# A change to a kernel

A Trainium2 kernel in Tile. Each change is traced through the code before it is run; then its result is given, and at the end why.

## The inputs

From the reference program:

~~~python
D_MODEL = 1024
BATCH = 1
SEQ = 512
DEPTH = 2
N_MIXERS = 2
NORM_EPS = 1e-6
D_RNN = 128 * round(4 * D_MODEL / (3 * 128))
LRU_BLOCKS = 16
LRU_BLOCK = D_RNN // LRU_BLOCKS
LRU_C = 8.0
CONV_WIDTH = 4
FOX_HEADS = 16
FOX_HEAD_DIM = D_MODEL // FOX_HEADS
QUERY_BLOCK = 128
PEER_HEADS = 8
PEER_KEYS = 128
PEER_EXPERTS = PEER_KEYS * PEER_KEYS
PEER_TOPK = 16
PEER_QDIM = 256
PEER_HALF = PEER_QDIM // 2
TOKEN_CHUNK = 128
kernel_name = 'hybrid_rglru_fox_peer_adaln'
~~~

The reference program's inputs, by name, type and shape:

~~~text
x: float32 [1, 512, 1024]
c: float32 [1, 1024]
l0_mix_norm_g: float32 [1024]
l0_mix_mod_w: float32 [1024, 3072]
l0_mix_mod_b: float32 [3072]
l0_lru_in_w: float32 [1024, 2816]
l0_lru_conv_w: float32 [4, 1408]
l0_lru_conv_b: float32 [1408]
l0_lru_ra_w: float32 [16, 88, 88]
l0_lru_ra_b: float32 [1408]
l0_lru_ri_w: float32 [16, 88, 88]
l0_lru_ri_b: float32 [1408]
l0_lru_lambda: float32 [1408]
l0_lru_out_w: float32 [1408, 1024]
l0_ffn_norm_g: float32 [1024]
l0_ffn_mod_w: float32 [1024, 3072]
l0_ffn_mod_b: float32 [3072]
l0_peer_q_w: float32 [1024, 2048]
l0_peer_subkey1: float32 [8, 128, 128]
l0_peer_subkey2: float32 [8, 128, 128]
l0_peer_u: float32 [16384, 1024]
l0_peer_v: float32 [16384, 1024]
l1_mix_norm_g: float32 [1024]
l1_mix_mod_w: float32 [1024, 3072]
l1_mix_mod_b: float32 [3072]
l1_fox_in_w: float32 [1024, 4112]
l1_fox_f_b: float32 [16]
l1_fox_q_norm_g: float32 [64]
l1_fox_k_norm_g: float32 [64]
l1_fox_out_w: float32 [1024, 1024]
l1_ffn_norm_g: float32 [1024]
l1_ffn_mod_w: float32 [1024, 3072]
l1_ffn_mod_b: float32 [3072]
l1_peer_q_w: float32 [1024, 2048]
l1_peer_subkey1: float32 [8, 128, 128]
l1_peer_subkey2: float32 [8, 128, 128]
l1_peer_u: float32 [16384, 1024]
l1_peer_v: float32 [16384, 1024]
~~~

## The kernel

This version passes the check below. Parts that the changes do not touch are left out, as marked.

~~~python
import itertools
import concourse.bass as bass
import concourse.tile as tile
from concourse import mybir
F32 = mybir.dt.float32
F32R = mybir.dt.float32r
BF = mybir.dt.bfloat16
F16 = mybir.dt.float16
I32 = mybir.dt.int32
U32 = mybir.dt.uint32
AF = mybir.ActivationFunctionType
OP = mybir.AluOpType
AX = mybir.AxisListType
PSUM = bass.MemoryType.PSUM
S = 512
D = 1024
TC = S // 128
KD = D // 128
DR = 1408
NR = DR // 128
EPS = 1e-6
# ... lines 22 to 28 stand in the diff
ROWN = [TOPK // (i + 1) for i in range(TOPK)]
ROWO = [sum(ROWN[:i]) for i in range(TOPK)]
NCAND = sum(ROWN)
NEG = -3.0e38
NFIRST = 68
XT = 32
EARLY = (4, 0, 0, 2, 0, 2, 2, 2)
NEARLY = sum(EARLY)
PUMP = (4.15, 1.35)
QROWS = 6
LAG = 2
AHEAD = 6
RX = 20
RS = 1.6
GP = ((54.4 + 1.3 * RX) * RS + 119.7 + 1.35 * (XT - RX)) / (NFIRST - 13)
GSCALE = 32768.0
M1 = 6
RING = 8
MB = 2
LP = 1.55
AT = 4
LAGR = 5
LAGP = 2
# ... lines 52 to 57 stand in the diff
    return tc.tile_pool(reuse_waits="tile", **kw)
def padded(pool, n, shape, dtype, **kw):
    size = 1
    for x in shape[1:]:
        size *= x
    t = pool.tile([shape[0], n + size], dtype, **kw)[:, n:]
    return t if len(shape) == 2 else t.rearrange("p (a b c) -> p a b c", b=shape[2], c=shape[3])
def bcast_rows(ap, n, length):
    return bass.AP(tensor=ap.tensor, offset=ap.offset, ap=[[0, n], [1, length]])
def setup(tc, ctx, g, x, c, out):
    nc = tc.nc
    g.tc, g.nc = tc, nc
    g.const = ctx.enter_context(pool(tc, name="const", bufs=1))
    g.hp = ctx.enter_context(pool(tc, name="hp", bufs=1))
    g.wraw = ctx.enter_context(pool(tc, name="wraw", bufs=2))
    g.wsp = ctx.enter_context(pool(tc, name="wsp", bufs=4))
    g.rows = ctx.enter_context(pool(tc, name="rows", bufs=1))
    g.small = ctx.enter_context(pool(tc, name="small", bufs=2))
    g.work = ctx.enter_context(pool(tc, name="work", bufs=2))
    g.dram = ctx.enter_context(pool(tc, name="dram", bufs=1, space=bass.MemoryType.DRAM))
    g.sc = g.const.tile([128, D], F32, name="sc")
    nc.sync.dma_start(g.sc, bcast_rows(c, 128, D))
    nc.scalar.activation(g.sc, g.sc, AF.Silu)
    xs = [g.dram.tile([S, D], F32, name=f"xs{i}") for i in range(3)]
    g.outs = [x[0], *xs, out[0]]
    g.xdram = x[0]
    ji = offsets(g, g.work)
    g.ident = g.const.tile([128, 128], F32, name="ident")
    nc.vector.tensor_scalar(g.ident, ji, 0.0, None, op0=OP.is_equal)
    g.identr = g.const.tile([128, 128], F32R, name="identr")
    nc.vector.tensor_copy(g.identr, g.ident)
    g.mhalf = g.const.tile([128, 1], F32, name="mhalf")
    nc.vector.memset(g.mhalf, -0.5)
    g.spare = g.const.tile([128, 48], F32, name="spare")
    g.order = range(TC)
    g.nw = None
def offsets(g, pool):
    ji = pool.tile([128, 128], I32, name="ji", tag="ji", bufs=1)
    g.nc.gpsimd.iota(ji, pattern=[[1, 128]], base=0, channel_multiplier=-1)
    return ji
def load_x(g, queue):
# ... lines 99 to 103 left out
def x_loads(g, queue):
# ... lines 105 to 108 left out
    for t in range(TC):
# ... lines 110 to 112 left out
        yield
def store_x(g, t, half=None):
    ds = slice(0, D) if half is None else slice(half * 512, half * 512 + 512)
# ... lines 116 to 122 left out
class Stream:
    def __init__(self, g, items, ahead=3):
        self.g, self.ahead = g, ahead
        self.blocks = [(i, b) for i in items for b in range(i[2])]
        self.raw, self.parts = None, []
# ... lines 128 to 135 left out
    def fetch(self):
        (src, shape, n), b = next(x for x in self.blocks[len(self.parts):] if x[1] == 0)
        self.loads += 1
        raw, bufs = self.g.wraw, 2
# ... lines 140 to 143 left out
    def fill(self, last):
        g, nc = self.g, self.g.nc
        last = min(last, len(self.blocks) - 1)
        while len(self.parts) <= last:
            (src, shape, n), b = self.blocks[len(self.parts)]
# ... lines 149 to 155 left out
            if src is self.folded:
                self.pin(nc.scalar.activation(hi, raw, AF.Copy))
                c = slice(32, 32 + FH)
                self.pin(nc.vector.tensor_sub(hi[:, :, c], raw[:, :, c], hi[:, :, :FH]))
                self.parts.append((hi,))
                continue
# ... lines 162 to 167 left out
            self.parts.append((hi, lo))
    def more(self, n):
        self.pin = self.g.tc.keep_in_program_order
        self.fill(len(self.parts) + n - 1)
        self.pin = lambda x: x
    def take(self, ahead=None):
        self.fill(self.n + (self.ahead if ahead is None else ahead))
        self.n += 1
        got, self.parts[self.n - 1] = self.parts[self.n - 1], None
        return got
def mod_gen(g, pool, mwT, sub, rows, bufs=2, pin=True, queue=None, ring=None, unit=1.2):
    nc = g.nc
    rows = list(rows)
    def load(r):
        wf = pool.tile([128, D], F32, name="mw", tag="gat", bufs=ring or bufs)
        (queue or nc.sync).dma_start(wf, mwT[r])
        return wf
    got = [load(r) for r in rows[:bufs]]
    yield 0.01
    for k, r in enumerate(rows):
        wf = got.pop(0)
        dot = g.small.tile([128, 1], F32, name="mdot", tag="mdot")
        i = nc.vector.scalar_tensor_tensor(wf, wf, 1.0, g.sc, op0=OP.mult, op1=OP.mult, accum_out=dot)
        if pin:
            g.tc.keep_in_program_order(i)
        if KD <= r < 2 * KD:
            nc.vector.tensor_scalar(dot, dot, sub.b[:, r:r + 1], 1.0, op0=OP.add, op1=OP.add)
# ... lines 195 to 199 left out
        yield unit
def mod_pool(g, pool, mwT, sub, rows, bufs):
    nc = g.nc
    V, A, P = nc.vector, nc.scalar, nc.gpsimd
    pin = g.tc.keep_in_program_order
    if any(KD <= r < 2 * KD for r in rows):
        bg = pool.tile([128, KD], F32, name="mbg", tag="mbg", bufs=1)
        V.scalar_tensor_tensor(bg, sub.b[:, KD:2 * KD], 1.0, sub.g, op0=OP.add, op1=OP.mult)
    def summed(r, wf):
        dot = pool.tile([128, 1], F32, name="qdot", tag="qdot", bufs=4)
        pin(A.activation(wf, wf, AF.Copy, accum_out=dot))
        if KD <= r < 2 * KD:
            A.activation(sub.cols[r], dot, AF.Identity, scale=sub.g[:, r - KD:r - KD + 1], bias=bg[:, r - KD:r - KD + 1])
        else:
            A.activation(sub.cols[r], dot, AF.Identity, bias=sub.b[:, r:r + 1])
    def load(r):
        wf = pool.tile([128, D], F32, name="mq", tag="mq", bufs=bufs)
        nc.sync.dma_start(wf, mwT[r])
        return wf
    got = [load(r) for r in rows[:bufs - LAG]]
    late = []
    yield
    for k, r in enumerate(rows):
        wf = got.pop(0)
        pin(P.tensor_tensor(wf, wf, g.sc, op=OP.mult))
        late.append((r, wf))
# ... lines 226 to 229 left out
        yield
    for x in late:
        summed(*x)
def later(credit):
    yield credit
# ... lines 235 to 238 left out
    ps = psum.tile([128, S], F32, name="pacc", tag="acc")
# ... lines 240 to 245 left out
    ps = psum.tile([128, 4, 128], F32, name="nat", tag=tag, bufs=bufs)
# ... lines 247 to 251 left out
def split(g, hi, lo, raw, eng=None):
    g.nc.scalar.activation(hi, raw, AF.Copy)
    (eng or g.nc.vector).tensor_sub(lo, raw, hi)
def norm_first(g, mwT, sub):
    tc, nc = g.tc, g.nc
    V, A, T = nc.vector, nc.scalar, nc.tensor
# ... lines 258 to 262 left out
    with pool(tc, name="mw0", bufs=10) as mw, pool(tc, name="nw", bufs=2) as nw, \
# ... lines 264 to 268 left out
        def loads():
# ... lines 270 to 277 left out
            for k in range(1, KD):
                fetch(KD + k)
                fetch(k)
                if k in (1, 3):
                    yield
                    g.stream.fetch()
            yield
# ... lines 285 to 287 left out
        V.scalar_tensor_tensor(bg, sub.b[:, KD:2 * KD], 1.0, sub.g, op0=OP.add, op1=OP.mult)
# ... lines 289 to 294 left out
        def dot(r):
            wf = rows.pop(r).rearrange("p a b -> p (a b)")
            d = nw.tile([128, 1], F32, name="dot", tag="dot", bufs=4)
            pin(V.scalar_tensor_tensor(wf, wf, 1.0, g.sc, op0=OP.mult, op1=OP.mult, accum_out=d))
            def column():
                if r < KD:
                    pin(A.activation(cols[r], d, AF.Identity, bias=sub.b[:, r:r + 1]))
                else:
                    k = r - KD
                    pin(A.activation(cols[r], d, AF.Identity, scale=sub.g[:, k:k + 1], bias=bg[:, k:k + 1]))
# ... lines 305 to 315 left out
        w, ps, hold = [], [], []
# ... lines 317 to 328 left out
        def finish(k):
            hk = nw.tile([128, S], F32, name="hk", tag="hk")
            pin(A.activation(hk, xt[k], AF.Identity, scale=cols[KD + k], bias=cols[k]))
# ... lines 332 to 355 left out
def normed_rows(g, nw, t, bufs=3):
    nc = g.nc
    V, A = nc.vector, nc.scalar
# ... lines 359 to 361 left out
    half = [slice(i * D // 2, (i + 1) * D // 2) for i in range(2)]
    for i in range(2):
        A.activation(xn[:, half[i]], X[:, half[i]], AF.Square, scale=D ** -0.5, accum_out=ss[:, i:i + 1])
    ms = nw.tile([128, 1], F32, name="ms", tag="ms")
    V.tensor_scalar(ms, ss[:, 0:1], ss[:, 1:2], EPS, op0=OP.add, op1=OP.add)
# ... lines 367 to 371 left out
def squares(g, t, i):
# ... lines 373 to 376 left out
    half = slice(i * D // 2, (i + 1) * D // 2)
    g.tc.keep_in_program_order(g.nc.scalar.activation(xn[:, half], g.X[t][:, half], AF.Square, scale=D ** -0.5,
                                                      accum_out=ss[:, i:i + 1]))
def root(g, t):
    _, ss, ms, rs = g.rown[t]
    pin = g.tc.keep_in_program_order
    pin(g.nc.vector.tensor_scalar(ms, ss[:, 0:1], ss[:, 1:2], EPS, op0=OP.add, op1=OP.add))
    pin(g.nc.gpsimd.tensor_tensor(rs, ms, g.mhalf, op=OP.pow))
def scaled(g, t):
    xn, rs = g.rown[t][0], g.rown[t][3]
    for i in range(2):
        half = slice(i * D // 2, (i + 1) * D // 2)
        g.tc.keep_in_program_order(g.nc.vector.tensor_scalar(xn[:, half], g.X[t][:, half], rs, None, op0=OP.mult))
def norm(g, cols, ffn):
    tc, nc = g.tc, g.nc
    V, A, T = nc.vector, nc.scalar, nc.tensor
# ... lines 393 to 395 left out
    with pool(tc, name="hw", bufs=2) as nw, pool(tc, name="nps1", bufs=1, space=PSUM) as psum:
        if ffn:
            tc.keep_in_program_order(A.activation(g.spare[:, 0:1], g.mhalf, AF.Gelu))
        def finish(k, src, cs, act):
            n = cs.stop - cs.start
            hk = nw.tile([128, n], F32, name="hk", tag=f"hk{n}")
            A.activation(hk.rearrange("p (t c) -> p t c", c=128), src, AF.Identity, scale=cols[KD + k], bias=cols[k])
# ... lines 403 to 407 left out
        def blocks(xn, parts):
            for k in range(KD):
                T.transpose(parts[k // 4][:, k % 4, :], xn[:, k * 128:(k + 1) * 128], g.ident)
        cs = slice(first * 128, first * 128 + (TC - 1) * 128)
# ... lines 412 to 434 left out
        yield h
        with pool(tc, name="npsb", bufs=1, space=PSUM) as psumb:
            b = [psumb.tile([128, 4, 128], F32, name=f"xb{i}") for i in range(2)]
            blocks(xn, b)
            yield
            for k in range(KD):
                finish(k, b[k // 4][:, k % 4, :].unsqueeze(1), slice(last * 128, last * 128 + 128), False)
            yield psumb.tile([128, S], F32, name="xc")
# ... lines 443 to 447 left out
    ps = [psum.tile([128, S], F32, name="pacc", tag="acc")[:, :n] for _ in range(m)]
# ... lines 449 to 461 left out
    ps = (psum.tile([128, S], F32, name="pacc", tag="acc") if bank is None else bank)[:, :n]
# ... lines 463 to 475 left out
def out_plan(src, nk):
    plan = []
    for half in range(2):
        k = 0
        while k < nk:
            n = 2 if k + 4 <= nk else 1
            m = min(2, nk - k)
            plan.append((src[half][:, k:k + n * m, :], (m, 512), n))
            k += n * m
    return plan
def out_proj(g, psum, y, nk, grow, bg, third):
    T = g.nc.tensor
    yhi, ylo = y
    load_x(g, g.nc.gpsimd)
    for half in range(2):
# ... lines 491 to 494 left out
        def products(t, w, k0, n):
            ts = slice(t * 128, (t + 1) * 128)
# ... lines 497 to 509 left out
        for t in range(TC):
# ... lines 511 to 514 left out
            add_gated(g, t, slice(half * 512, half * 512 + 512), acc[t], grow)()
# ... lines 516 to 531 left out
    def tile(self, *a, **k):
        self.n += 1
        return self.pools[(self.n - 1) % len(self.pools)].tile(*a, **k)
# ... lines 535 to 551 left out
def lru_plan(in_w, gates, out_w):
    plan = []
    for j in range(NR + 1):
        if j < NR:
            plan += [(in_w[j], (KD, 128), 2)]
        if j == NR or j and j % 2 == 0:
            plan += [(gates[o], (2, 3, 128), 1) for o in range(j - 2 + j % 2, j)]
    return plan + out_plan(out_w, NR)
def lru(g, h, head, conv, bias, lam, during, grow_fn, after):
    tc, nc = g.tc, g.nc
    V, A = nc.vector, nc.scalar
    with pool(tc, name="lruy", bufs=1) as ly:
# ... lines 564 to 566 left out
        with pool(tc, name="lru", bufs=1) as lp, pool(tc, name="lruw", bufs=2) as lw:
# ... lines 568 to 580 left out
            A.activation(th, az, AF.Tanh, scale=0.5)
            V.tensor_scalar(den, th, 3.0, None, op0=OP.add)
            V.reciprocal(den, den)
            V.tensor_scalar(u, th, -1.0, 1.0, op0=OP.mult, op1=OP.add)
# ... lines 585 to 594 left out
            with pool(tc, name="lps2", bufs=2, space=PSUM) as psum2:
# ... lines 596 to 599 left out
                def gates(chunks):
                    sg, T, m = {}, {}, {}
                    for o in chunks:
                        gh, gl = g.stream.take()
                        ins = [i for i in (o - 1, o, o + 1) if 0 <= i < NR]
                        for w in range(2):
# ... lines 606 to 611 left out
                            sg[o, w] = lw.tile([128, S], F32, name=f"sg{w}", tag=f"sg{w}")
                            A.activation(sg[o, w], ps, AF.Tanh, scale=0.5, bias=gb[:, w, o:o + 1])
                    for o in chunks:
                        r = sg[o, 0]
                        T[o] = lw.tile([128, S], F32, name="T", tag="T")
                        A.activation(T[o], r, AF.Tanh, scale=sp2[:, o:o + 1], bias=sp2[:, o:o + 1])
                        A.activation(r, r, AF.Exp, scale=sp4[:, o:o + 1], bias=sp4[:, o:o + 1])
                    for o in chunks:
                        m[o] = lw.tile([128, S], F32, name="m", tag="m")
                        tc.keep_in_program_order(A.activation(m[o], T[o], AF.Sqrt, scale=0.25))
                    for o in chunks:
                        a, i_ = sg[o, 0], sg[o, 1]
                        V.scalar_tensor_tensor(m[o], a, 1.0, m[o], op0=OP.add, op1=OP.mult)
                        V.scalar_tensor_tensor(i_, i_, 1.0, xc[o], op0=OP.add, op1=OP.mult)
                        V.tensor_mul(m[o], m[o], i_)
                        hs = T[o]
                        V.tensor_tensor_scan(hs, a, m[o], 0.0, op0=OP.mult, op1=OP.add)
                        V.tensor_mul(hs, hs, ge[o])
                        split(g, yhi[:, o, :], ylo[:, o, :], hs)
                for j in range(NR):
# ... lines 632 to 636 left out
                    A.activation(xc[j], ps, AF.Identity, scale=cv[:, j, 3:4], bias=cv[:, j, 4:5])
                    for k in (2, 1, 0):
                        V.scalar_tensor_tensor(xc[j], xp[:, k:k + S], cv[:, j, k:k + 1], xc[j],
                                               op0=OP.mult, op1=OP.add)
                    xh[j] = lw.tile([128, S], F32R, name="xh", tag="xh", bufs=4)
                    xl[j] = lw.tile([128, S], F32R, name="xl", tag="xl", bufs=4)
                    split(g, xh[j], xl[j], xc[j])
# ... lines 644 to 657 left out
def finish_mixer(g, y, nk, grow, after):
    with pool(g.tc, name="ysp", bufs=1) as yp, pool(g.tc, name="mw", bufs=2) as mw, \
# ... lines 660 to 663 left out
        for k in range(nk):
            split(g, yhi[:, k, :], ylo[:, k, :], y[:, k, :])
        out_proj(g, psum, (yhi, ylo), nk, grow, Background(*after(mw)), mw)
def atanh2(g, out, u, u2):
    V = g.nc.vector
    V.tensor_mul(u2, u, u)
    n = 8
    V.tensor_scalar(out, u2, 2.0 / (2 * n + 1), 2.0 / (2 * n - 1), op0=OP.mult, op1=OP.add)
    for k in range(n - 2, -1, -1):
        V.tensor_mul(out, out, u2)
        V.tensor_scalar(out, out, 2.0 / (2 * k + 1), None, op0=OP.add)
# ... lines 675 to 687 left out
def peer_plan(q_w, sk, uT, v):
    plan = []
    up = [(uT[c], (KD, 128), 2) for c in range(PK // 2)]
    for hd in range(PH):
        q = (q_w[hd], (KD, 128), 2)
        ups = [up[c // 2] for c in ups_after(hd)[::2]]
        plan += [q, (sk[hd], (2, 128), 1), *ups] if hd else [*ups, q, (sk[hd], (2, 128), 1)]
    down = [(v[c], (2, 512), 2) for c in range(PK // 2)]
    plan += [up[c // 2] for c in FIRST[NEARLY::2]]
    for k in range(-AHEAD // 2, PK // 2):
        if k >= 0:
            plan.append(down[k])
        if k + AHEAD // 2 < PK // 2 and not stored(k + AHEAD // 2):
            plan.append(up[k + AHEAD // 2])
    return plan
def peer(g, norm_fn, u, v, grow_fn, query_rows, nq, last_rows, nd, cost):
    tc, nc = g.tc, g.nc
    V, A, T = nc.vector, nc.scalar, nc.tensor
    ND = nd * 128
    NB = ND // 16
    NX = ND - XT
# ... lines 709 to 711 left out
    with pool(tc, name="pk", bufs=1) as pk:
# ... lines 713 to 724 left out
        def first_up(psum, c, ps=None):
# ... lines 726 to 729 left out
        done = proj_early(g, eps, h, 2, NX, lambda: next(steps))
        bank = next(steps)
        for i, c in enumerate(ups_after(0)):
            if i == 2:
                done.append(proj_t(g, None, h, NX, bank))
            first_up(eps, c, done[i] if i < 3 else None)
# ... lines 736 to 762 left out
        def search(hd):
# ... lines 764 to 767 left out
            for i in range(8):
                n = ROWN[i]
                V.tensor_tensor(cand[:, :, ROWO[i]:ROWO[i] + n], v2[:, :, 0:n],
                                v1[:, :, i:i + 1].to_broadcast([128, TC, n]), op=OP.add)
            V.tensor_tensor(cand[:, :, ROWO[8]:NCAND], v1[:, :, 8:16],
                            v2[:, :, 0:1].to_broadcast([128, TC, 8]), op=OP.add)
# ... lines 774 to 833 left out
        def fold(x, n, last):
            while n > 2:
                V.tensor_tensor(x[:, 0:n // 2, :], x[:, 0:n:2, :], x[:, 1:n:2, :], op=OP.add)
                n //= 2
            a, b = (x[:, i, :].rearrange("p (h k) -> p h k", h=PH) for i in range(2))
            V.tensor_tensor(last, a, b, op=OP.add)
        def route_half(t, q):
# ... lines 841 to 872 left out
            yield RS * (2.75, 3.4)[q]
# ... lines 874 to 879 left out
            yield RS * (2.5, 3.85)[q]
        def weights():
# ... lines 882 to 885 left out
            V.tensor_reduce(gs, ex, axis=AX.X, op=OP.add)
            V.reciprocal(gs, gs)
        def route(t):
            for q in range(2):
                yield from route_half(t, q)
# ... lines 891 to 896 left out
            if t >= nd - 1:
                ei = (pk if t >= nd else rt).tile([128, 128], I32, name="ei", tag="ei" if t >= nd else "back")
                V.scalar_tensor_tensor(ei, e[0], float(PK), e[1], op0=OP.mult, op1=OP.add)
                e.append(ei)
            yield RS * 1.1
        def looked_up(t, pu, pw, psum):
            pin = tc.keep_in_program_order
            gt, ei = routes[t][2:]
            own = slice(128 - XT, 128)
            def groups(to, of):
                for s in range(SG):
                    nc.gpsimd.dma_start(to[s * XT:(s + 1) * XT], of[own, s * XT:(s + 1) * XT])
# ... lines 909 to 912 left out
            def fetch(j):
                if j < RX:
# ... lines 915 to 918 left out
                    else:
                        if n == 0:
                            env["pair"] = pw.tile([128, 2, D], F32, name="two", tag=tag, bufs=3 if tag == "st" else 2)
                        r = env["pair"][:, n]
# ... lines 923 to 931 left out
            for s in range(SG - 1):
                nc.gpsimd.dma_start(hn[s * XT:(s + 1) * XT], hn[own])
            yield 0.1
            yield 0.1
            for j in range(XT):
                while len(rows) <= j:
# ... lines 938 to 940 left out
                    yield 0.1
# ... lines 942 to 946 left out
                yield 1.35 if "xr" in env else RS * 1.3
            A.activation(act, act, AF.Gelu)
            back = rt.tile([128, 128], F32, name="back", tag="back")
            for s in range(SG):
                nc.gpsimd.dma_start(back[own, s * XT:(s + 1) * XT], act[s * XT:(s + 1) * XT])
            yield 0.1
            V.tensor_mul(back[own], back[own], gt[own])
            most = rt.tile([128, 1], F32, name="mostc")
            V.memset(most, 1.0)
            V.tensor_reduce(most[own], back[own], axis=AX.X, op=OP.max, apply_absolute_value=True)
            V.tensor_scalar(most[own], most[own], 1.0e-30, None, op0=OP.max)
            inv = rt.tile([128, 1], F32, name="inv")
            V.reciprocal(inv[own], most[own])
            V.tensor_scalar(gt[own], back[own], inv[own], None, op0=OP.mult)
            V.tensor_copy(back, most.to_broadcast([128, 128]))
            env["back"] = back
        def most_of(psum):
# ... lines 964 to 966 left out
            yield 0.1
        def between_steps(main, side, credit):
            due = 0.0
            for x in main:
                yield x
                due += x
                while side and due > 0:
# ... lines 974 to 976 left out
                    else:
                        yield c
                        due -= credit[int("xr" in env)]
            if side:
                yield from side
        def dense_gates(t, pu, pw, psum, todo):
# ... lines 983 to 1002 left out
            yield 1.5
            def products(n, p2, pg):
                st = pw.tile([128, 128, 16], F32, name="st", tag="st", bufs=3)
                for q in range(4):
# ... lines 1007 to 1015 left out
                    A.activation(st[:, :, q * 4:q * 4 + 4], gps.rearrange("p t e -> p e t"), AF.Copy, scale=1.0 / GSCALE)
# ... lines 1017 to 1021 left out
            for b in range(8):
                bs = slice(b * 16, b * 16 + 16)
# ... lines 1024 to 1030 left out
                yield 2.4
                if todo:
                    products(*todo.pop())
                    yield 0.1
# ... lines 1035 to 1038 left out
                yield 2.3
# ... lines 1040 to 1042 left out
        def gathered(t, out):
# ... lines 1044 to 1054 left out
            for j in range(0, RING, 2):
                tc.keep_in_program_order(nc.gpsimd.tensor_copy(act[:, 127:128], env["gated"][:, 0, 0:1]))
                ahead += [fetch(u, j), fetch(u, j + 1)]
                yield 0.0
            for j in range(128):
# ... lines 1060 to 1064 left out
                yield 1.2
            A.activation(act, act, AF.Gelu)
            V.tensor_mul(act, act, gt)
            for j in range(128):
# ... lines 1069 to 1074 left out
                else:
                    i = V.scalar_tensor_tensor(acc, r, w, acc, op0=OP.mult, op1=OP.add)
                tc.keep_in_program_order(i)
                yield 1.2
            out.append(acc)
            if last_rows:
                yield from last_rows(env["gat"])
# ... lines 1082 to 1095 left out
        with pool(tc, name="ups", bufs=1, space=PSUM) as psum:
# ... lines 1097 to 1101 left out
            with pool(tc, name="pu", bufs=1) as pu, pool(tc, name="pw", bufs=2) as pw:
                todo = []
                order = (nd - 1, *range(nd - 1), *range(nd, TC))
                parts = [*[route(t) for t in order], *[dense_gates(t, pu, pw, psum, todo) for t in range(nd)]]
                bg = Background(parts[0], between_steps(itertools.chain(*parts[1:-1]), looked_up(nd - 1, pu, pw, psum), (RS * 1.85, 4.6)),
                                parts[-1], most_of(psum))
# ... lines 1108 to 1119 left out
        with pool(tc, name="vw", bufs=2) as vw, pool(tc, name="vps", bufs=2, space=PSUM) as psum:
# ... lines 1121 to 1144 left out
            def gated(c):
# ... lines 1146 to 1155 left out
                env["gated"] = wh
                return lambda: pin(V.tensor_sub(wl, at, wh))
            def expert_out(i, t, halves=(0, 1)):
                wh, wl, vh, vl = ready[i]
                ts = slice(t * 128, (t + 1) * 128)
# ... lines 1161 to 1171 left out
            gated(0)()
            low = gated(2)
            for i in range(0, PK - 4, 2):
# ... lines 1175 to 1178 left out
                for j in (i, i + 1):
# ... lines 1180 to 1183 left out
                    if j > i:
                        low = gated(j + 3) if j + 3 < PK else None
# ... lines 1186 to 1197 left out
            for t in range(TC - 1, -1, -1):
# ... lines 1199 to 1202 left out
                    scaled(g, 1)
                late = []
                for d in range(2):
                    ds = slice(d * 512, d * 512 + 512)
                    if t == 0 and not g.outs:
                        for i in last:
                            expert_out(i, t, (d,))
                    add = add_gated(g, t, ds, acc[t][d] if t < nd else rest[t - nd][0][:, ds], env["grow"])
                    if t:
                        add()
                        if g.outs:
                            squares(g, t, d)
                    else:
                        late.append(add)
                for d, add in enumerate(late):
                    add()
                    if not g.outs:
                        store_x(g, t, d)
                if not g.outs:
                    if t:
                        store_x(g, t)
                elif t:
                    if t < TC - 1:
                        scaled(g, t + 1)
                    root(g, t)
                    if t == 1:
                        g.stream.more(1)
            g.order = range(TC - 1, -1, -1)
def log_sigmoid(g, lp, z, n):
    V, A = g.nc.vector, g.nc.scalar
    a, b, c, d = (lp.tile([n, S], F32, name=f"ls{i}", tag=f"ls{i}") for i in range(4))
    A.activation(a, z, AF.Abs)
    A.activation(a, a, AF.Tanh, scale=0.5)
    V.tensor_scalar(b, a, 3.0, None, op0=OP.add)
    V.reciprocal(b, b)
    V.tensor_scalar(a, a, -1.0, 1.0, op0=OP.mult, op1=OP.add)
    V.tensor_mul(a, a, b)
    atanh2(g, c, a, b)
    V.tensor_scalar(d, z, 0.0, None, op0=OP.min)
    V.tensor_sub(d, d, c)
    return d
# ... lines 1244 to 1251 stand in the diff
    V, A, T = nc.vector, nc.scalar, nc.tensor
    cx = g.dram.tile([FH, 2, 4, S], F32R, name="cx")
    with pool(tc, name="foxy", bufs=1) as fy:
        y = fy.tile([128, KD, S], F32, name="y")
        eguard = pool(tc, name="eps", bufs=2, space=PSUM)
        eps = eguard.__enter__()
        order = list(g.order)
        with pool(tc, name="fox", bufs=1) as fp:
            steps = norm_fn()
            hhi, hlo = h = next(steps)
            vt = fp.tile([128, TC, D], F32, name="vt")
            def values(half, own, psum, ws, between=None):
                acc = {t: psum.tile([128, 512], F32, name="vacc", tag="vacc", bufs=2) for t in own}
                for i in range(KD // 2):
                    if len(ws) == i:
                        ws.append(g.stream.take(0))
                    whi, wlo = ws[i]
                    if between and i == 2:
                        between()
                    for k in (2 * i, 2 * i + 1):
                        for t in own:
                            ts = slice(t * 128, (t + 1) * 128)
                            T.matmul(acc[t], hhi[:, k, ts], whi[:, k % 2, :], start=(k == 0), stop=False)
                            T.matmul(acc[t], hhi[:, k, ts], wlo[:, k % 2, :], start=False, stop=False)
                            T.matmul(acc[t], hlo[:, k, ts], whi[:, k % 2, :], start=False, stop=(k == KD - 1))
                for t in own:
                    A.activation(vt[:, t, half * 512:half * 512 + 512], acc[t], AF.Copy, scale=0.5)
            ws = []
            values(0, order[:2], eps, ws, lambda: next(steps))
            for _ in steps:
                pass
            qgc = fp.tile([128, 1], F32, name="qgc")
            nc.sync.dma_start(qgc, qg)
            kgc = fp.tile([128, 1], F32, name="kgc")
            nc.sync.dma_start(kgc, kg)
            V.tensor_scalar(qgc, qgc, FE ** -0.5, None, op0=OP.mult)
            fbc = fp.tile([FH, 1], F32, name="fbc")
            nc.sync.dma_start(fbc, fb)
            sel = fp.tile([128, 128 + NU * 4 - 2], F32, name="sel")
            V.memset(sel, 0.0)
            for hd in range(2):
# ... lines 1293 to 1301 left out
            with pool(tc, name="foxf", bufs=1) as ff, \
# ... lines 1303 to 1305 left out
                wf, = g.stream.take()
                for k in range(KD):
                    for x in h:
                        T.matmul(ps, wf[:, k, :], x[:, k, :], start=(k == 0 and x is hhi), stop=(k == KD - 1 and x is hlo))
                z = ff.tile([FH, S], F32, name="z")
                A.activation(z, ps[32:32 + FH], AF.Copy)
                V.scalar_tensor_tensor(z, ps[:FH], fbc, z, op0=OP.add, op1=OP.add)
                lf = log_sigmoid(g, ff, z, FH)
                one = ff.tile([FH, S], F32, name="one")
                V.tensor_tensor(one, z, z, op=OP.is_equal)
                cum = ff.tile([FH, S], F32, name="cum")
                V.tensor_tensor_scan(cum, one, lf, 0.0, op0=OP.mult, op1=OP.add)
                oner = ff.tile([FH, S], F32R, name="oner")
                V.tensor_copy(oner, one)
                ch = ff.tile([FH, S], F32R, name="ch")
                cl = ff.tile([FH, S], F32R, name="cl")
                split(g, ch, cl, cum)
                nch = ff.tile([FH, S], F32R, name="nch")
                ncl = ff.tile([FH, S], F32R, name="ncl")
                V.tensor_scalar(nch, ch, -1.0, None, op0=OP.mult)
                V.tensor_scalar(ncl, cl, -1.0, None, op0=OP.mult)
                for side, rows in enumerate(((oner, oner, ch, cl), (nch, ncl, oner, oner))):
                    for i, r in enumerate(rows):
                        tc.keep_in_program_order(nc.gpsimd.dma_start(cx[:, side, i, :], r))
                for i in range(2):
                    for u in range(NU):
                        ps = psum.tile([128, 128], F32, name="selps", tag="selps", bufs=2)
                        T.transpose(ps, chosen(i, u), g.ident)
                        A.activation(selT[:, i, u, :], ps, AF.Copy)
                ws = []
                values(1, order[:2], eps, ws)
                values(1, order[2:], psum, ws)
            eguard.__exit__(None, None, None)
            with pool(tc, name="foxw", bufs=2) as fw, \
                    pool(tc, name="fps", bufs=2, space=PSUM) as psum:
                pin = tc.keep_in_program_order
                n = S // NU
                stacks, pending = {}, []
                count = {"chunk": 0, "slot": 0}
                def product(*a, **k):
                    pin(T.matmul(*a, **k))
                def soon(chunks, act, slot=0):
                    pending.append((count["chunk"] + chunks, slot, act))
                def proj(done):
                    whi, wlo = g.stream.take()
                    ps = psum.tile([128, S], F32, name="pacc", tag="acc")
                    for k in range(KD):
                        product(ps, whi[:, k, :], hhi[:, k, :], start=(k == 0), stop=False)
                        product(ps, whi[:, k, :], hlo[:, k, :], start=False, stop=False)
                        product(ps, wlo[:, k, :], hhi[:, k, :], start=False, stop=(k == KD - 1))
                        if k == KD - 1:
                            done(ps)
                        yield
                def early_gate(j):
# ... lines 1360 to 1372 stand in the diff
                        def done(ps):
                            sqs.append(fw.tile([128, S], F32, name="sq", tag="sq", bufs=2))
                            A.activation(sqs[i], ps, AF.Square)
                            raw.append(fw.tile([128, S], F32, name="raw", tag=f"raw{i}"))
                            A.activation(raw[i], ps, AF.Copy, scale=gc)
                            if i:
                                soon(SQL, squares)
                        return done
                    def squares():
                        ss = psum.tile([128, n], F32, name="ssq", tag="n", bufs=1)
                        for i, sq in enumerate(sqs):
                            for u in range(NU):
                                product(ss, chosen(i, u), sq[:, u * n:(u + 1) * n], start=(i == 0 and u == 0),
                                        stop=(i == 1 and u == NU - 1))
                        V.tensor_scalar(ss, ss, 1.0 / FE, EPS, op0=OP.mult, op1=OP.add)
                        V.reciprocal(ss, ss)
                        A.activation(ss, ss, AF.Sqrt)
                        root.extend(fw.tile([128, n], F32R, name=x, tag=x, bufs=1) for x in ("rh", "rl"))
                        split(g, *root, ss)
                        soon(lag, lambda: scaled_by(0))
                        soon(lag + 2, lambda: scaled_by(1))
                        soon(lag + 2, lambda: stacked(j, raw), (j - 1) * 8)
                    def scaled_by(i):
                        b = psum.tile([128, S], F32, name="rsb", tag="n", bufs=1)
                        for u in range(NU):
                            us = slice(u * n, (u + 1) * n)
                            product(b[:, us], selT[:, i, u, :], root[0], start=True, stop=False)
                            product(b[:, us], selT[:, i, u, :], root[1], start=False, stop=True)
                        V.tensor_mul(raw[i], raw[i], b)
                    for i, gc in enumerate((qgc, kgc)):
                        yield from proj(evicted(i, gc))
                def stacked(j, raw):
                    qn, kn = raw
                    stacks[j] = []
                    for par in range(2):
                        own = slice(par * 64, par * 64 + 64)
                        oth = slice(64 - par * 64, 128 - par * 64)
                        hd = j * 2 + par
                        qs = fw.tile([128, S], F32R, name="qs", tag="qs", bufs=4)
                        qx = fw.tile([68, S], F32R, name="qx", tag="qx", bufs=4)
                        A.activation(qs[own], qn[own], AF.Copy)
                        V.tensor_sub(qs[oth], qn[own], qs[own])
                        A.activation(qx[0:64], qn[own], AF.Copy)
                        nc.gpsimd.dma_start(qx[64:68], cx[hd, 0])
                        stacks[j].append([qs, qx])
                    for par in range(2):
                        own = slice(par * 64, par * 64 + 64)
                        oth = slice(64 - par * 64, 128 - par * 64)
                        hd = j * 2 + par
                        ks = fw.tile([128, S], F32R, name="ks", tag="ks", bufs=4)
                        kx = fw.tile([68, S], F32R, name="kx", tag="kx", bufs=4)
                        A.activation(ks[own], kn[own], AF.Copy)
                        A.activation(ks[oth], kn[own], AF.Copy)
                        V.tensor_sub(kx[0:64], kn[own], ks[own])
# ... lines 1427 to 1440 stand in the diff
                def due(every=False):
                    k = 0
                    while k < len(pending):
                        c, slot, act = pending[k]
                        if count["slot"] >= slot and (every or count["chunk"] >= c):
                            pending.pop(k)
                            act()
                        else:
                            k += 1
                def step(m=1):
                    for _ in range(m):
                        if live[0]:
                            live[0] = next(fill, 0) is None
                        count["chunk"] += 1
                        due()
                class Head:
                    pass
                def scores(x, qb):
                    if qb == 0:
                        x.pt = []
                    m = (qb + 1) * 128
                    qsl = slice(qb * 128, m)
                    qs, qx, ks, kx = stacks[x.j][x.par]
                    sc = psum.tile([128, S], F32, name="s", tag="s")
                    product(sc[:, :m], qs[:, qsl], ks[:, :m], start=True, stop=False)
                    product(sc[:, :m], qx[:, qsl], kx[:, :m], start=False, stop=True)
                    nm = fw.tile([128, 1], F32, name="nm", tag="nm", bufs=4)
                    V.tensor_tensor_reduce(out=sc[:, :m], in0=sc[:, :m], in1=mask[:, S - m:], scale=-1.0, scalar=-NEG,
                                           op0=OP.add, op1=OP.min, accum_out=nm)
                    p = fw.tile([128, S], F32, name="p", tag="p", bufs=3)
                    l = fw.tile([128, 1], F32, name="l", tag="l", bufs=4)
                    A.activation(p[:, :m], sc[:, :m], AF.Exp, bias=nm, scale=-1.0, accum_out=l)
                    V.reciprocal(l, l)
                    V.tensor_scalar(p[:, :m], p[:, :m], l, None, op0=OP.mult)
                    return p
                def turned(x, qb, p):
                    tp = psum.tile([128, TC, 128], F32, name="tp", tag="tp")
                    for kb in range(qb + 1):
                        pin(T.transpose(tp[:, kb, :], p[:, kb * 128:kb * 128 + 128], g.ident))
                    half = qb // 2
                    if qb == 2 * half:
                        x.pt.append([fw.tile([128, qb + 2, 256], F32R, name=f"{t}{half}", tag=f"{t}{half}", bufs=1)
                                     for t in ("pth", "ptl")])
                    pth, ptl = x.pt[half]
                    hsl = slice(qb % 2 * 128, qb % 2 * 128 + 128)
                    split(g, pth[:, :qb + 1, hsl], ptl[:, :qb + 1, hsl], tp[:, :qb + 1, :])
                def summed(x, half):
                    if half == 0:
                        x.o = psum.tile([128, S], F32, name="o", tag="o", bufs=1)
                    nk = 2 * half + 2
                    for kb in range(nk):
                        first = max(0, kb - 2 * half) * 128
                        v = x.vs[:, kb, 2 * x.par:2 * x.par + 2, :].rearrange("p a b -> p (a b)")
                        for w in x.pt[half]:
                            product(x.o[:, half * 256 + first:half * 256 + 256], v, w[:, kb, first:],
                                    start=(kb == 0 and w is x.pt[half][0]), stop=(kb == nk - 1 and w is x.pt[half][1]))
                    if half == 0:
                        return
# ... lines 1499 to 1511 stand in the diff
                while True:
                    i = count["slot"]
                    hd, qb = divmod(i, TC)
                    now = None
                    if i < slots:
                        x = Head()
                        x.j, x.par = divmod(hd, 2)
                        if qb == 0:
                            heads.append(x)
                        x = heads[-1]
                        now = (x, qb, scores(x, qb))
                    elif not pending and not live[0]:
                        break
                    at = (i - LAGP - LAGS) % TC, (i - LAGP - LAGS) // TC
                    if at[0] == 0 and 0 <= at[1] < 2 * KD:
                        x = heads[at[1]]
                        if x.par:
                            x.vs, x.vj = heads[at[1] - 1].vs, heads[at[1] - 1].vj
                        else:
                            x.vs = fw.tile([128, TC, 4, 64], F32R, name="vs", tag="vs", bufs=1)
                            x.vj = vt[:, :, x.j * 128:(x.j + 1) * 128]
                            split(g, x.vs[:, :, 0:4:3, :], x.vs[:, :, 1:3, :], x.vj.rearrange("p t (a b) -> p t a b", b=64))
                    pace += PACE
                    m = int(pace)
                    pace -= m
                    step(m - m // 2)
                    before.append(now)
                    was = before.pop(0) if len(before) > LAGP else None
                    if was:
                        turned(*was)
                    step(m // 2)
                    if at[0] in (1, 3) and 0 <= at[1] < 2 * KD:
                        summed(heads[at[1]], at[0] // 2)
                    count["slot"] += 1
                    due()
                    if i % 6 == 2:
                        bg.pump(1.2)
                    if i == slots - 8:
                        grow = grow_fn(psum)
                bg.finish()
        finish_mixer(g, y, KD, grow, after)
def model(tc, *aps):
    from contextlib import ExitStack
# ... lines 1555 to 1557 left out
    with ExitStack() as ctx:
        setup(tc, ctx, g, a["x"], a["c"], a["out"])
        mods = {p: Ctx() for p in subs}
        for p, m in mods.items():
            m.g = g.const.tile([128, KD], F32, name="gain_" + p)
            m.b = g.const.tile([128, 3 * KD], F32, name="bias_" + p)
            m.gate = g.const.tile([128, KD], F32, name="gate_" + p)
            m.cols = [g.const.tile([128, 1], F32, name=f"col_{p}{r}") for r in range(2 * KD)]
            m.cols += [m.gate[:, r:r + 1] for r in range(KD)]
# ... lines 1567 to 1572 left out
        gate = range(16, 24)
        every = (*first, *gate)
        def mod(p, pool, rows=(*first, *gate), bufs=2, queue=tc.nc.gpsimd, ring=None):
# ... lines 1576 to 1578 left out
        def grow(p):
            return lambda psum: row_of(g, psum, mods[p].gate, "grow")
# ... lines 1581 to 1584 left out
        g.stream = Stream(g, lru_plan(*arg("lru_", "in", "gates", "out"))
                          + peer_plan(*arg("l0_", "qw", "sk", "uT", "vp"))
                          + fox_plan(*arg("fox_", "qk", "v", "f", "og", "out"))
                          + peer_plan(*arg("l1_", "qw", "sk", "uT", "vp")))
# ... lines 1589 to 1593 left out
        lru(g, h, head, *arg("lru_", "conv", "bias", "lam"),
            lambda p: (mod("l0_mix", p, gate, MB), mod("l0_ffn", p, first, MB), mod("l1_mix", p, every[:AT], MB)),
            grow("l0_mix"), lambda p: ())
        peer(g, normed("l0_ffn"), flat("l0_u"), flat("l0_v"), grow("l0_ffn"),
             lambda p: (queried("l0_ffn", p, gate), queried("l1_mix", p, every[AT:])), 30 / 15, None, 3, PUMP)
        fox(g, normed("l1_mix"), *arg("fox_", "fb", "qg", "kg"), lambda p: (mod("l1_ffn", p, first[M1:], 1),),
            grow("l1_mix"), lambda p: (later(2.4), mod("l1_ffn", p, first[:M1], 4)))
        peer(g, normed("l1_ffn"), flat("l1_u"), flat("l1_v"), grow("l1_ffn"),
             lambda p: (queried("l1_ffn", p, gate),), 9 / 15, None, 3, PUMP)
        drop_x(g)
def layouts(inp):
# ... lines 1605 to 1628 left out
    for w, name in enumerate(("l0_lru_ra_w", "l0_lru_ri_w")):
        blk = f[name]
        n, b = blk.shape[0], blk.shape[1]
        full = np.zeros((DR, DR), np.float32)
        for i in range(n):
            full[i * b:(i + 1) * b, i * b:(i + 1) * b] = blk[i]
# ... lines 1635 to 1645 left out
    wf = np.zeros((D, 128), np.float32)
    wf[:, :FH] = wf[:, 32:32 + FH] = w[:, 3 * D:3 * D + FH]
    o["fox_f"] = blocks(wf)[0]
# ... lines 1649 to 1663 left out
NAMES = ["x", "c",
# ... lines 1665 to 1667 left out
         *(l + n for l in ("l0_", "l1_") for n in ("qw", "sk", "uT", "u", "v", "vp")),
         "out"]
def kernel(**inputs):
    import concourse.bacc as bacc
    from concourse.bass_utils import run_bass_kernel_spmd
# ... lines 1673 to 1681 left out
~~~

## The check

Each version is built for the chip and then run in the instruction-level simulator with its race detector on. The run must end, and the outputs must be finite and agree with the reference within bounds. A version can fail by a data race, a semaphore race, a deadlock, NaN or inf, wrong values, a read of memory that it has not written, or a refusal by the build. The simulator fills memory that was never written with NaN and refuses most reads of bytes that still belong to an earlier tile. Tile gives a tile its slot at its first write; tiles of one tag take their slots in the order in which the code first writes them, while other ready work may be reordered; a deadlock over slots is found when the kernel is built. The race detector takes semaphore waits and drains, with what follows from them, as order. Queue order serves between TensorE's matmuls and transposes, except in the row-tile case below; on another engine it does not order a compute instruction's write after an earlier compute instruction's read, whatever the distance. It also counts as data races, when nothing orders them, two engines on one PSUM bank and 32-partition quadrant, reads included; two matmuls from different row tiles of one tiling mode into one bank and quadrant; and two Pool instructions in which different Q7 cores both read or both write the same 16 partitions, the cores being counted from each operand's start partition. A wait on an engine's compute instruction covers its earlier compute instructions. Most reads of SBUF or PSUM bytes last written under another tensor's name are refused, padding included.

## Change 1, to the kernel above

~~~diff
--- before.py
+++ after.py
@@ -22,7 +22,6 @@
 FH = 16
 FE = 64
 NU = 2
-LATE = 2
 PH = 8
 PK = 128
 TOPK = 16
@@ -52,6 +51,7 @@
 LAGS = 1
 SQL = 4
 PACE = 2.15
+FOXED = [(int(x[0] == "G"), int(x[1])) for x in "P0 G0 G1 P1 P2 P3 P4 G2 P5 P6 P7 G3 G4 G5 G6 G7".split()]
 class Ctx:
     pass
 def pool(tc, **kw):
@@ -1244,8 +1244,8 @@
 def fox_plan(wqk, wv, wf, wog, out_w):
     blk = (KD, 128)
     vp = out_plan(wv, KD)
-    plan = vp[:KD // 4] + [(wf, blk, 1)] + vp[KD // 4:] + [(wqk[0], blk, 2)] + [(wog[j], blk, 1) for j in range(LATE)]
-    plan += [(wqk[j], blk, 2) for j in range(1, KD)] + [(wog[j], blk, 1) for j in range(LATE, KD)]
+    plan = vp[:KD // 4] + [(wf, blk, 1)] + vp[KD // 4:]
+    plan += [(wog[j], blk, 1) if gate else (wqk[j], blk, 2) for gate, j in FOXED]
     return plan + out_plan(out_w, KD)
 def fox(g, norm_fn, fb, qg, kg, during, grow_fn, after):
     tc, nc = g.tc, g.nc
@@ -1360,13 +1360,6 @@
                     def done(ps):
                         A.activation(y[:, j, :], ps, AF.Tanh, scale=0.5)
                     return proj(done)
-                def late_gate(j):
-                    def done(ps):
-                        sg = fw.tile([128, S], F32, name="sg", tag="sq", bufs=2)
-                        A.activation(sg, ps, AF.Tanh, scale=0.5)
-                        soon(0, lambda: V.scalar_tensor_tensor(y[:, j, :], sg, 1.0, y[:, j, :], op0=OP.add, op1=OP.mult),
-                             (j + 1) * 8 + LAGP + LAGS)
-                    return proj(done)
                 def pair(j, lag):
                     raw, root, sqs = [], [], []
                     def evicted(i, gc):
@@ -1427,14 +1420,8 @@
                         nc.gpsimd.dma_start(kx[64:68], cx[hd, 1])
                         stacks[j][par] += [ks, kx]
                 def fillers():
-                    yield from pair(0, 12)
-                    for j in range(LATE):
-                        yield from early_gate(j)
-                    yield from pair(1, LAGR)
-                    for j in range(2, KD):
-                        yield from pair(j, LAGR)
-                    for j in range(LATE, KD):
-                        yield from late_gate(j)
+                    for gate, j in FOXED:
+                        yield from early_gate(j) if gate else pair(j, LAGR if j else 12)
                 bg = Background(*during(fw))
                 fill = fillers()
                 live = [True]
@@ -1499,13 +1486,12 @@
                     own = slice(x.par * 64, x.par * 64 + 64)
                     oth = slice(64 - x.par * 64, 128 - x.par * 64)
                     yj = y[own, x.j, :].rearrange("p (a b) -> p a b", b=128)
-                    to = x.vj[own] if x.j < LATE else yj
+                    to = x.vj[own]
                     parts = [x.o[w].rearrange("p (a b) -> p a b", b=128) for w in (own, oth)]
                     A.activation(to, parts[1], AF.Copy)
                     V.tensor_tensor(to, parts[0], to, op=OP.add)
-                    if x.j < LATE:
-                        V.scalar_tensor_tensor(yj, yj, 1.0, to, op0=OP.add, op1=OP.mult)
-                step(4 * KD + LATE * KD)
+                    V.scalar_tensor_tensor(yj, yj, 1.0, to, op0=OP.add, op1=OP.mult)
+                step(6 * KD)
                 heads, before = [], []
                 pace = 0.0
                 slots = 8 * KD
~~~

### Trace

1. The diff, in its order.
- `LATE = 2` goes. Its printed uses in `fox_plan`, `fillers`, `summed` and the opening `step` are all replaced.
- `FOXED` is added: 16 pairs (gate flag, j), in the order P0 G0 G1 P1 P2 P3 P4 G2 P5 P6 P7 G3 G4 G5 G6 G7.
- `fox_plan` lays out the weight stream in that order: `wog[j]` blocks with 1 part, `wqk[j]` with 2.
- `late_gate` goes, and with it tile `sg` of tag `sq` and a deferred multiply into `y[:, j, :]`.
- `fillers` follows `FOXED`, with lag 12 for j = 0 and `LAGR` = 5 otherwise.
- `summed` always uses `to = x.vj[own]`, and always multiplies into `yj`.
- The opening `step(4 * KD + LATE * KD)` becomes `step(6 * KD)`.

2. Do plan and consumer take the same weights? `fox_plan` iterates `FOXED` after the values and `wf`, and `fillers` iterates the same list. `pair` calls `proj` twice, hence two `take()`; the plan gives `wqk[j]` n = 2. A gate calls `proj` once and the plan gives 1. The generators run strictly one after another, so the takes come in plan order. Every index 0..7 appears once as P and once as G. Closed by `yield from early_gate(j) if gate else pair(...)`, which parses as `yield from (… if gate else …)`.

3. The opening step: 4·8 + 2·8 = 48 before, and 6·8 = 48 now. Each `proj` yields KD = 8 times, so P costs 16 chunks and G costs 8. The first 48 chunks hold P0 (16), G0 (24), G1 (32), P1 (48), the same prefix as before. Each `next(fill)` issues one k, and `done(ps)` runs at k = 7 before that yield, so a block's eviction falls in its last chunk.

4. Cumulative chunk at which each later block ends: P2 64, P3 80, P4 96, G2 104, P5 120, P6 136, P7 152, G3 160, G4 168, G5 176, G6 184, G7 192.

5. Is each pair stacked before `scores` reads `stacks[x.j]`? `soon(SQL, squares)` adds 4, then `soon(lag + 2, stacked)` adds 7, so stacking is due 11 chunks after the pair ends. Before slot i the count is 48 + floor(2.15·i).
- j = 2: 75 against 48 + 34 = 82 at slot 16.
- j = 3: 91 against 48 + 51 = 99 at slot 24.
- j = 4: 107 against 48 + 68 = 116 at slot 32.
- j = 5: 131 against 48 + 86 = 134 at slot 40.
- j = 6: 147 against 48 + 103 = 151 at slot 48.
- j = 7: 163 against 48 + 120 = 168 at slot 56.

The slot floor `(j - 1) * 8` is passed in each case. The pairs are in time, and G2 before P5 still leaves 3 chunks of room.

6. Is `x.vj[own]` a safe target for j ≥ 2? It is `vt[:, :, j*128:(j+1)*128]`, written in full by `values`. Its one other reader is `split` into `x.vs`, traced at half step 0 of the even head, which copies both parities. The odd head reuses `vs` without reading `vj`. So overwriting `vj` at half step 3 comes after that read in the code, and Tile orders the WAR. Shapes: `vj[own]` is [64, 4, 128] and the parts are [64, 4, 128] from [64, 512]. Closed by `x.vs, x.vj = heads[at[1] - 1].vs, heads[at[1] - 1].vj`.

7. Operands: the ScalarE copy reads PSUM and writes SBUF. The VectorE add takes one PSUM input and one SBUF input, within the PSUM page's one-PSUM-input limit. The final multiply has `yj` and `to` both in SBUF, on the same partitions `own`, so both start in the same quadrant. Legal. The removed `sg` only frees rotation in tag `sq`; the remaining users are `sqs`, two per pair with bufs = 2.

8. Who writes `yj` before `V.scalar_tensor_tensor(yj, yj, 1.0, to, op0=OP.add, op1=OP.mult)`? For every j it is now only `early_gate(j)`, through `A.activation(y[:, j, :], ps, AF.Tanh, scale=0.5)`. In the earlier code, j ≥ 2 first wrote `yj` itself through `to`, and the gate multiplied in later. So now gate j must be traced before the final part of `summed` for both heads of j.

9. When does `summed` reach that part? `at = (i - 3) % 4, (i - 3) // 4`; half 1 is called at `at[0] == 3`, for head 2j + par. Hence i = 8j + 6 for par 0 and 8j + 10 for par 1. Both `step` calls of slot i precede it, so the chunk count is 48 + floor(2.15·(i + 1)).
- j = 0: i = 6, chunk 48 + 15 = 63; G0 ended at 24. In time.
- j = 1: i = 14, chunk 48 + 32 = 80; G1 ended at 32. In time.
- j = 2: i = 22, chunk 48 + floor(49.45) = 97; G2 ends at 104. Late by 7 chunks.

10. Could something hold that multiply back until chunk 104? The removed `late_gate` used `soon(0, …, (j + 1) * 8 + LAGP + LAGS)` to defer; that call is gone. In `summed` the multiply follows the add directly, with no `soon` or `pending`. At chunk 97 G2 has issued only its first k, and its `done` has not been called. Nothing printed writes `y[:, 2, :]` earlier: `y = fy.tile(...)` is only allocated. Lines 1360–1371 and 1499–1511 stand in the diff, so no writer hides there.

11. The later gates are worse. G3 ends at 160, while j = 3 reads at i = 30, chunk 48 + 66 = 114. G7 ends at 192, while j = 7 reads at i = 62, chunk 48 + 135 = 183. Each gate for j ≥ 2 misses its par 0 head. For j = 2, par 1 reads at i = 26, chunk 48 + 58 = 106, after G2.

12. What follows on the machine? Tile takes dependencies from traced accesses. The read of `y[0:64, 2, :]` has no earlier writer in the trace, and the later tanh becomes a write after it. So no reordering can bring the gate forward. `y` has its slot since G0's write, but columns 2·512..3·512 were not written under its name. They hold NaN, or bytes of an earlier tile, which the simulator refuses. If the run went on, the late tanh would also overwrite the product, giving wrong values.

13. Weighing: stream order, pair timing, operand legality and the reuse of `vt` all close. The certain fault is the read of `y[0:64, 2, :]` at slot 22 before gate 2 is evicted at chunk 104. It is met on every schedule, before any wrong output could be compared. The forecast is a refused read of memory not written under that tile.

Verdict before the run: it reads memory that it has not written, or goes out of bounds (chance of passing: 3 in 100).

### Result

The version read memory that it had not written, or went out of bounds.

~~~text
RuntimeError: Attempt to read data for sbuf tensor y_14800 (id: 2177) accessed memory that's potentially conflicting with
  - hn_2319 (line 63, 
~~~

## Trying a fix

Steps 9 to 12 found this: the tensor `y_14800` in the message is `y`, and slot 22 multiplies `y[0:64, 2, :]` before gate 2's tanh, leaving bytes of `hn_2319`. The message is cut after `line 63,`. The multiply has to wait for its gate, for every j.

~~~diff
--- before.py
+++ after.py
@@ -1424,4 +1424,6 @@
                         yield from early_gate(j) if gate else pair(j, LAGR if j else 12)
                 bg = Background(*during(fw))
+                gate_end = {j: KD * sum(2 - kind for kind, _ in FOXED[:n_ + 1])
+                            for n_, (gate, j) in enumerate(FOXED) if gate}
                 fill = fillers()
                 live = [True]
@@ -1491,5 +1493,6 @@
                     A.activation(to, parts[1], AF.Copy)
                     V.tensor_tensor(to, parts[0], to, op=OP.add)
-                    V.scalar_tensor_tensor(yj, yj, 1.0, to, op0=OP.add, op1=OP.mult)
+                    soon(gate_end[x.j] - count["chunk"],
+                         lambda: V.scalar_tensor_tensor(yj, yj, 1.0, to, op0=OP.add, op1=OP.mult))
                 step(6 * KD)
                 heads, before = [], []
~~~

`gate_end` gives 104 for gate 2 and 192 for gate 7. `step` calls `next(fill, 0)` before it raises the count and calls `due`, so each tanh precedes its multiply. The sum waits in `vt`, whose slice for that j is already split. Pair timing and weight order are unchanged, and the loop cannot end while `pending` holds a multiply. Slot 66 is still reached, since `fill` ends after chunk 192. Left-out lines and a fault hidden behind the first remain the risk. Chance of passing: 88 in 100.

The patched version passed the check.

The run confirms that every read of `y` now has its gate before it; the patched version was not run on a chip. The patch cures the fault. It gives up the immediate multiply: ten heads wait for their gate, from head 4 to head 14, and the others run theirs at the next `due`. The products of those ten could instead be finished in the gate's `done`, where their sums already stand; the sums of the other six come after their tanh. No hunk was tested alone.

## Why change 1 failed

The rule is the check's own: most reads of bytes last written under another tensor's name are refused, and this VectorE read of `y` is one of them. Before the change, `if x.j < LATE` kept the direct multiply to pairs whose gates ended in the opening chunks. For the others `to` was `yj` itself, so `summed` wrote those bytes first, and `late_gate` multiplied them through `soon` at a slot after both heads. That j = 2 is the place follows from the counts; the message prints no index.

By the code a chip would be harmed too (not run): it would multiply leftovers, and the late tanh would then overwrite the product.

The trace in hindsight. Steps 8 to 10 decided it: sole writer `early_gate`, read at chunk 97, write at chunk 104. Their counts hold on recount, as do those of step 11.

Step 5 is false: "stacking is due 11 chunks after the pair ends". `done` runs before `count["chunk"] += 1`, so the due chunks are 74, 90, 106, 130, 146 and 162, ten after. Its "3 chunks of room" for P5 comes out right only because a second count is off too: the float 2.15 lies just below its decimal value, so 40 additions with `int(pace)` give 85 and the count before slot 40 is 133, not 134.

Step 6's "written in full by `values`" rests partly on left-out lines: no printed call fills half 0 for `order[2:]`.

The message settles step 12's alternative as another tile's bytes, `hn_2319`. Step 12's second fault, the tanh overwriting the product, is absent from the patched version: there each tanh is issued before its multiply.

To carry over. When a deferred multiply is replaced by one at a fixed place, count for every index whether the operand's write is issued before that place, from the first trip where the order of the work changes.
